# A change to a kernel

A Trainium2 kernel in raw Bass. Each change is traced through the code before it is run; then its result is given, and at the end why.

## The inputs

From the reference program:

~~~python
D_MODEL = 1024
BATCH = 1
SEQ = 512
DEPTH = 1
CTX_LEN = 256
GRID_W = 64
N_MIXERS = 3
CHUNK = 64
Q_BLOCK = 128
EPS = 1e-6
GDN_HEADS = 8
GDN_DK = D_MODEL // GDN_HEADS
GDN_DV = D_MODEL // GDN_HEADS
GDN_CONV = 5
GDN_IN = 2 * GDN_HEADS * GDN_DK + 2 * GDN_HEADS * GDN_DV + 4 * GDN_HEADS
MLSTM_HEADS = 8
MLSTM_DQK = D_MODEL // (2 * MLSTM_HEADS)
MLSTM_DV = D_MODEL // MLSTM_HEADS
MLSTM_IN = 2 * MLSTM_HEADS * MLSTM_DQK + 2 * MLSTM_HEADS * MLSTM_DV + 4 * MLSTM_HEADS
ATTN_HEADS = 8
ATTN_KV_HEADS = 2
ATTN_GROUP = ATTN_HEADS // ATTN_KV_HEADS
ATTN_DH = D_MODEL // ATTN_HEADS
ATTN_IN = (ATTN_HEADS + 2 * ATTN_KV_HEADS) * ATTN_DH
ROPE_THETA = 10000.0
FFN_DIM = ((8 * D_MODEL // 3 + 127) // 128) * 128
FFN_CONV = 3
F32 = jnp.float32
DEPTH_2 = 2
MEM_LEN = 256
MASK_VALUE = -1e30
TINY = 1e-30
A_HEADS = 8
A_NOPE = 64
A_ROPE = 32
A_V = 64
A_Q_RANK = 384
A_KV_RANK = 256
A_QBLOCK = 128
B_HEADS = 8
B_DK = 128
B_DV = 64
B_CHUNK = 16
C_HEADS = 8
C_KV_HEADS = 2
def setup_inputs(seed=0):
    out = dict(first_inputs(seed))
    for name, value in second_inputs(seed + 1).items():
        if name != "x":
            out[name + "_2"] = value
    return out
def setup_inputs(seed=0):
    import zlib
    import numpy as np
    out = dict(_drawn_inputs(seed))
    spreads = {}
    factors = {'c_ctx': 3.87,
     'norm1_g': 5.922,
     'norm2_g': 5.338,
     'ffn_conv_b': 8.0,
     'gdn_norm_g': 8.0,
     'a_gq_2': 8.0,
     'a_gkv_2': 8.0,
     'b_gout_2': 6.671,
     'c_sink_2': 8.0,
     'g_x_2': 8.0,
     'g_mem_2': 8.0,
     'g_ffn_2': 2.676,
     'g_final_2': 2.821}
    for name, (base, spread) in spreads.items():
        noise = np.random.default_rng([zlib.crc32(name.encode()), seed]).standard_normal(out[name].shape)
        drawn = base * np.exp(spread * noise) if base else spread * noise
        out[name] = jnp.asarray(drawn.astype(out[name].dtype))
    for name, factor in factors.items():
        out[name] = (out[name] * factor).astype(out[name].dtype)
    return out
~~~

## The kernel

This version passes the check below. Parts that the changes do not touch are left out, as marked.

~~~python
import math
import numpy as np
import concourse.mybir as mybir
F32 = mybir.dt.float32
F32R = mybir.dt.float32r
ALU = mybir.AluOpType
ACT = mybir.ActivationFunctionType
AXX = mybir.AxisListType.X
EPS = 1e-6
BL = 1024
NRAW = 4
NHI = 3
FF = 2816
WIN_COLS = {}
_o = 0
for _n, _w in (("cq", 384), ("ckv", 256), ("kr", 32), ("bq", 1024), ("bff", 1024), ("bfb", 1024), ("bi", 512),
               ("bg", 512), ("q", 512), ("k", 128), ("v", 128), ("ga", 1024), ("gb", 1024), ("gc", 1024)):
    WIN_COLS[_n] = _o
    _o += _w
def const_table():
    i = np.arange(128)
    cols = {}
    parts = []
    def add(name, a):
        cols[name] = (sum(p.shape[1] for p in parts), a.shape[1])
        parts.append(np.ascontiguousarray(a, np.float32))
# ... lines 27 to 51 left out
def level_table():
    i = np.arange(128)
    r, c = i[:, None], i[None, :]
    out = []
    for d in range(2):
        for b in (1, 2, 4, 8, 16, 32, 64):
            pair = (r // (2 * b)) == (c // (2 * b))
            low = pair & ((r // b) % 2 == 1) & ((c // b) % 2 == 0)
            m = low if d == 0 else low.T
            out.append(np.where(m, -1.0, 0.0))
    return np.concatenate(out, 1).astype(np.float32)
# ... lines 63 to 75 left out
def vec_specs():
    specs = [("c", 8), ("c_ctx", 8), ("b_mod", 48), ("n1", 8), ("n2", 8), ("gconv", 120), ("fconv", 66), ("fcb", 22),
             ("gng", 1), ("fin1", 8), ("dtb", 16), ("alog", 16), ("blb", 32), ("fin2", 8), ("mem_relb", 8)]
    for l in range(2):
        specs += [(f"gmix{l}", 8), (f"gq{l}", 3), (f"gkv{l}", 2), (f"gout{l}", 1), (f"gx{l}", 8), (f"gmem{l}", 8),
                  (f"gffn{l}", 8), (f"sink{l}", 8)]
    cols, o = {}, 0
    for n, w in specs:
        cols[n] = (o, w)
        o += w
    return cols, o
def pack_vectors(a):
    cols, n = vec_specs()
    out = np.zeros((128, n), np.float32)
    def put(name, v):
        o, w = cols[name]
        out[:v.shape[0], o:o + w] = v
    def fold(v):
        return np.asarray(v).reshape(-1, 128).T
# ... lines 95 to 111 left out
    for l in range(2):
# ... lines 113 to 115 left out
        put(f"gout{l}", np.tile(np.asarray(a["b_gout_2"][l]), 2)[:, None])
# ... lines 117 to 121 left out
def pack_weights(a, plan, nblk):
    out = np.zeros((nblk, 128, BL), np.float32)
    for blk, off, (name, l, r0, cols), n in plan:
        w = np.asarray(a[name])[l] if l is not None else np.asarray(a[name])
        out[blk, :, off:off + n] = (w[r0:r0 + 128] if isinstance(r0, int) else w[r0])[:, cols]
    return out
class Eng:
    def __init__(self, sem):
        self.sem, self.n, self.q, self.seen = sem, 0, [], {}
    def wait(self, *toks):
        for t in toks:
            if t is None:
                continue
            if isinstance(t, list):
                self.wait(*t)
                continue
            sem, v = t
            key = id(sem)
            if self.seen.get(key, 0) < v:
                self.seen[key] = v
                self.q.append(("w", sem, v))
    def do(self, fn, *toks):
        self.wait(*toks)
        self.n += 1
        self.q.append(["i", fn, True])
        return (self.sem, self.n)
    def quiet(self, fn, *toks):
        self.wait(*toks)
        self.q.append(["i", fn, False])
    def mark(self):
        for it in reversed(self.q):
            if it[0] == "i":
                if not it[2]:
                    it[2] = True
                    self.n += 1
                return (self.sem, self.n)
        return None
    def emit(self, e):
        for it in self.q:
            if it[0] == "w":
                e.wait_ge(it[1], it[2])
            elif it[0] == "d":
                it[1](e).then_inc(it[2], 16)
            else:
                ins = it[1](e)
                if it[2]:
                    ins.then_inc(self.sem, 1)
class Slot:
    def __init__(self, ap):
        self.ap, self.free, self.held = ap, [], False
class Ring:
    def __init__(self, slots):
        self.slots, self.i = slots, 0
    def get(self):
        while True:
            s = self.slots[self.i % len(self.slots)]
            self.i += 1
            if not s.held:
                return s
    def hold(self):
        s = self.get()
        s.held = True
        return s
class Tile:
    pass
def bc4(ap, n=4):
    p, w = ap.shape
    return ap.unsqueeze(1).broadcast_to([p, n, w])
def bcl(ap, w):
    p, n = ap.shape
    return ap.unsqueeze(2).broadcast_to([p, n, w])
class Prog:
    def __init__(self, nc, ctx, d):
        self.nc, self.ctx, self.d = nc, ctx, d
        S = lambda n: ctx.enter_context(nc.semaphore(n))
        self.pe, self.act, self.dve, self.pool, self.sp = (Eng(S(f"s_{n}")) for n in ("pe", "act", "dve", "pool", "sp"))
        self.nsb = 0
        self.base = ((nc.sbuf_base + 63) // 64) * 64
        self.banks = Ring([Slot(ctx.enter_context(nc.psum_tensor(f"ps{i}", [128, 512], F32))[:, :]) for i in range(8)])
# ... lines 201 to 203 left out
        self.n_st = 0
        self.wsem = [S(f"s_w{i}") for i in range(NRAW)]
        self.ccols, _ = const_table()
        self.vcols, self.nv = vec_specs()
        nconst = sum(w for _, w in self.ccols.values())
        o = 0
        self.CON = self.sb("con", o, [128, nconst])
        o += nconst
        self.VEC = self.sb("vec", o, [128, self.nv])
        o += self.nv
        self.MISC = o
# ... lines 215 to 220 left out
        self.RAWO = o
        o += NRAW * BL
        self.HIO = o
        o += NHI * BL
        self.WORK = o
        self.END = (nc.sbuf_usable_end - self.base) // 4
        self.raw = self.sb("wraw", self.RAWO, [128, NRAW, BL])
        self.wlo = self.sb("wlo", self.RAWO, [128, NRAW, BL], F32R)
        self.whi = self.sb("whi", self.HIO, [128, NHI, BL], F32R)
        self.x = self.sb("x", self.X, [128, 8, 512])
# ... lines 231 to 234 left out
    def sb(self, name, off, shape, dt=F32):
        self.nsb += 1
        n = 1
        for s in shape[1:]:
            n *= s
        if hasattr(self, "END"):
            assert off + n <= self.END, (name, off, n, self.END)
        t = self.nc.alloc_sbuf_tensor_at(f"{name}_{self.nsb}", shape, dt, offset=self.base + 4 * off, align_bytes=4)
        return t[tuple(slice(None) for _ in shape)]
    def con(self, name):
        o, w = self.ccols[name]
        return self.CON[:, o:o + w]
    def vec(self, name):
        o, w = self.vcols[name]
        return self.VEC[:, o:o + w]
    def all(self):
        return [self.pe.mark(), self.act.mark(), self.dve.mark(), self.pool.mark()] + self.io
    def a(self, out, in_, func, *toks, bias=0.0, scale=1.0, acc=None):
        if acc is None:
            return self.act.do(lambda e: e.activation(out, in_, func, bias=bias, scale=scale), *toks)
        return self.act.do(lambda e: e.activation(out, in_, func, bias=bias, scale=scale, accum_out=acc), *toks)
    def tt(self, eng, out, a, b, op, *toks):
        return eng.do(lambda e: e.tensor_tensor(out, a, b, op), *toks)
    def ts(self, eng, out, a, s1, op0, *toks, s2=None, op1=None):
        if op1 is None:
            return eng.do(lambda e: e.tensor_scalar(out, a, s1, None, op0), *toks)
        return eng.do(lambda e: e.tensor_scalar(out, a, s1, s2, op0, op1), *toks)
    def stt(self, out, a, s, op0, b, op1, *toks):
        return self.dve.do(lambda e: e.scalar_tensor_tensor(out=out, in0=a, scalar=s, in1=b, op0=op0, op1=op1), *toks)
    def cp(self, eng, out, a, *toks):
        if eng is self.act:
            return self.a(out, a, ACT.Copy, *toks)
        return eng.do(lambda e: e.tensor_copy(out, a), *toks)
    def mm(self, out, lhsT, rhs, start, stop, *toks, skip=False):
        self.pe.quiet(lambda e: e.matmul(out, lhsT, rhs, start=start, stop=stop, skip_group_check=skip), *toks)
    def tr(self, out, in_, *toks):
        k = in_.shape[0]
        idn = self.con("id")[0:k, 0:k]
        self.pe.quiet(lambda e: e.transpose(out, in_, idn), *toks)
    def load(self, out, in_, *toks):
        self.sp.wait(*toks)
        sem = self.ctx.enter_context(self.nc.semaphore(f"s_ld{self.n_ld}"))
        self.n_ld += 1
        self.sp.q.append(("d", lambda e: e.dma_start(out, in_), sem))
        return (sem, 16)
    def store(self, out, in_, *toks):
        self.sp.wait(*toks)
        self.sp.q.append(("d", lambda e: e.dma_start(out, in_), self.s_st))
        self.n_st += 16
        return (self.s_st, self.n_st)
    def _issue(self, b):
        s = b % NRAW
        self.sp.wait(self.pe_done.get(b - NRAW))
        dst = self.raw[:, s, :]
        self.sp.q.append(("d", lambda e: e.dma_start(dst, self.wd[b]), self.wsem[s]))
        self.dmat[b] = (self.wsem[s], 16 * (b // NRAW + 1))
    def _split(self, b):
        hi, raw, lo = self.whi[:, b % NHI, :], self.raw[:, b % NRAW, :], self.wlo[:, b % NRAW, :]
        t = self.a(hi, raw, ACT.Copy, self.dmat[b], self.pe_done.get(b - NHI))
        t2 = self.tt(self.dve, lo, raw, hi.bitcast(F32), ALU.subtract, t, self.dmat[b])
        self.splitt[b] = [t, t2]
    def take(self, key, n):
        if self.off + n > BL:
            if self.blk < 0:
                for b in range(NRAW):
                    self._issue(b)
                self._split(0)
                self._split(1)
                self.blk = 0
            else:
                self.pe_done[self.blk] = self.pe.mark()
                self.blk += 1
                self._issue(self.blk + NRAW - 1)
                self._split(self.blk + 1)
            self.off = 0
        t = Tile()
        t.hi = self.whi[:, self.blk % NHI, self.off:self.off + n]
        t.lo = self.wlo[:, self.blk % NRAW, self.off:self.off + n]
        t.toks = self.splitt[self.blk]
        self.plan.append((self.blk, self.off, key, n))
        self.off += n
        return t
    def proj(self, keys, rhs, *toks, kt=None):
        nk = len(keys)
        for k, key in enumerate(keys):
            w = self.take(key, 128)
            for out, his, los in rhs:
                self.mm(out, w.hi, his[k], k == 0, False, w.toks, *toks, kt and kt[k])
                self.mm(out, w.hi, los[k], False, False)
                self.mm(out, w.lo, his[k], False, k == nk - 1)
        return self.pe.mark()
    def projT(self, keys, n, outs, his, los, *toks, kt=None):
        nk = len(keys)
        for k, key in enumerate(keys):
            w = self.take(key, n)
            for c, (out, first) in enumerate(outs):
                h, l = his[k][:, c * 128:(c + 1) * 128], los[k][:, c * 128:(c + 1) * 128]
                self.mm(out, h, w.hi, k == 0 and first, False, w.toks, *toks, kt and kt[k], skip=True)
                self.mm(out, l, w.hi, False, False, skip=True)
                self.mm(out, h, w.lo, False, k == nk - 1, skip=True)
        return self.pe.mark()
    def rroot(self, out, tmp, src, scale, *toks):
        n = out.shape[1]
        t = self.ts(self.dve, tmp, src, scale, ALU.mult, *toks, s2=EPS, op1=ALU.add)
        return self.tt(self.pool, out, tmp, self.con("mhalf")[:, 0:n], ALU.pow, t), t
    def rms(self, *a, **kw):
        return self.finish(self.rms_steps(*a, **kw))
    def finish(self, g):
        while True:
            try:
                next(g)
            except StopIteration as e:
                return e.value
    def rms_steps(self, xs, T, D, gains, dst, sq, *toks, shifts=None, pre=None, late=None):
        P, nk, nt = self, len(xs), T // 128
        ts = [pre]
        if pre is None:
            ts = []
            for k in range(nk):
                if k % 2 == 0:
                    ts.append(P.a(sq[k], xs[k], ACT.Square, *toks))
                else:
                    ts.append(P.tt(P.dve, sq[k], xs[k], xs[k], ALU.mult, *toks))
            yield
        b = P.banks.get()
        for c in range(nt):
            for k in range(len(ts)):
                P.mm(b.ap[:, c:c + 1], sq[k][:, c * 128:(c + 1) * 128], P.con("ones")[:, 0:1], k == 0, k == len(ts) - 1,
                     ts[k], b.free)
        tp = P.pe.mark()
        sm = P.sml.get()
        r, te = P.rroot(sm.ap[:, 0:nt], sm.ap[:, 8:8 + nt], b.ap[:, 0:nt], 1.0 / D, tp, sm.free)
        b.free = [te]
        yield
        b = P.banks.get()
        for c in range(nt):
            P.mm(b.ap[:, c * 128:(c + 1) * 128], sm.ap[:, c:c + 1].broadcast_to([128, 128]), P.con("id"), True, True,
                 r, b.free)
        tp = P.pe.mark()
        sm.free = [tp]
        outs, last = [None] * nk, None
        vs = {}
        for k in range(nk + 1):
            if k < nk:
                g = gains[:, k:k + 1]
                s = None if dst[0] == "f32" else P.tmp.get()
                v = dst[1][k] if s is None else s.ap[:, 0:T]
                last = P.stt(v, xs[k], g, ALU.mult, b.ap[:, 0:T], ALU.mult, tp, s and s.free, late, *toks)
                vs[k] = s, v, last
                outs[k] = [last]
            if k == 0 or dst[0] == "f32":
                continue
            s, v, tv = vs[k - 1]
            hi, lo = dst[1][k - 1], dst[2][k - 1]
            if shifts is None:
                t1 = P.a(hi, v, ACT.Copy, tv, tp)
                t2 = P.tt(P.dve if k % 2 else P.pool, lo, v, hi.bitcast(F32), ALU.subtract, t1, tv)
            else:
                sh = shifts[:, k - 1:k]
                t1 = P.a(hi, v, ACT.Identity, tv, tp, bias=sh)
                t2 = P.stt(lo, v, sh, ALU.add, hi.bitcast(F32), ALU.subtract, t1, tv)
            s.free = [t1, t2]
            outs[k - 1] = [t1, t2]
        b.free = [last]
        return outs
    def squares(self, border, off=None):
        o = self.WORK if off is None else off
        self.acc = self.sb("acc", o, [128, 512])
        self.accs = Ring([Slot(self.sb("accs", o + 512 + 512 * i, [128, 512])) for i in range(2)])
        self.acct = None
        self.accb = border
    def square(self, j, t):
        P = self
        if j == 0:
            P.acct = P.a(P.acc, P.x[:, j, :], ACT.Square, t, P.accb)
            return
        s = P.accs.get()
        t1 = P.a(s.ap, P.x[:, j, :], ACT.Square, t, s.free, P.accb)
        P.acct = P.tt(P.dve, P.acc, P.acc, s.ap, ALU.add, t1, P.acct)
        s.free = [P.acct]
    def split(self, hi, lo, src, *toks, eng=None):
        t1 = self.a(hi, src, ACT.Copy, *toks)
        t2 = self.tt(eng or self.dve, lo, src, hi.bitcast(F32), ALU.subtract, t1, *toks)
        return [t1, t2]
    def setup(self):
        P, d = self, self.d
        t = [P.load(P.CON, d["consts"]), P.load(P.VEC, d["vecs"]), P.load(P.x, d["xT"])]
        P.lvl = P.sb("lvl", P.BIAS, [128, 14, 128])
        t.append(P.load(P.lvl, d["levels"].rearrange("p (a b) -> p a b", b=128)))
        P.t0 = t
        m = P.MISC
        P.modv = P.sb("modv", m, [128, 48, 2])
        P.gain = P.sb("gain", m + 96, [128, 4, 8])
        P.svec = P.sb("svec", m + 144, [128, 8, 2])
        P.shi = P.sb("shi", m + 160, [128, 8, 2], F32R)
        P.slo = P.sb("slo", m + 176, [128, 8, 2], F32R)
        P.lb = P.sb("lb", m + 192, [128, 2, 2, 2, 8])
        P.lbt = P.sb("lbt", m + 256, [128, 6, 16])
        P.sml = Ring([Slot(P.sb("sml", m + 384 + 64 * i, [128, 64])) for i in range(8)])
        P.ps = P.sb("pst", m + 896, [128, 256])
        for e in (P.pe, P.act, P.dve, P.pool):
            e.wait(t)
    def mod_group(self, g):
        P = self
        b = P.banks.get()
        for k in range(8):
            w = P.take(("w_mod", 0, k * 128, slice(g * 512, g * 512 + 512)), 512)
            P.mm(b.ap[0:2, :], P.shi[:, k, :], w.hi, k == 0, False, w.toks, b.free, P.t_s)
            P.mm(b.ap[0:2, :], P.slo[:, k, :], w.hi, False, False)
            P.mm(b.ap[0:2, :], P.shi[:, k, :], w.lo, False, k == 7)
        row = P.mrow.get()
        t = P.cp(P.act, row.ap, b.ap[0:2, :], P.pe.mark(), row.free)
        b.free = [t]
        yield
        b = P.banks.get()
        for c in range(4):
            P.tr(b.ap[:, 2 * c:2 * c + 2], row.ap[:, c * 128:c * 128 + 128], t, b.free)
        tp = P.pe.mark()
        row.free = [tp]
        t = P.tt(P.dve, P.modv[:, 4 * g:4 * g + 4, :], b.ap[:, 0:8].rearrange("p (c v) -> p c v", v=2),
                 bcl(P.vec("b_mod")[:, 4 * g:4 * g + 4], 2), ALU.add, tp)
        b.free = [t]
        P.t_mod = t
    def block1(self):
        P, d = self, self.d
        W = P.WORK
        P.setup()
        cc = P.VEC[:, P.vcols["c"][0]:P.vcols["c"][0] + 16].rearrange("p (v k) -> p k v", v=2)
        t = P.a(P.svec, cc, ACT.Sigmoid)
        t = P.tt(P.dve, P.svec, P.svec, cc, ALU.mult, t)
        P.t_s = P.split(P.shi, P.slo, P.svec, t)
        HHI = P.sb("hhi", W, [128, 8, 512], F32R)
        HLO = P.sb("hlo", W + 4096, [128, 8, 512], F32R)
        HSQ = P.sb("hsq", W, [128, 8, 512])
        CHI = P.sb("chi", W + 8192, [128, 8, 256], F32R)
        CLO = P.sb("clo", W + 10240, [128, 8, 256], F32R)
        CSQ = P.sb("csq", W + 8192, [128, 8, 256])
        QT = P.sb("qt", W + 12288, [128, 4, 512])
        KT = P.sb("kt", W + 14336, [128, 4, 768])
        KM = P.sb("km", W + 17408, [128, 6, 512])
        VM = P.sb("vm", W + 20480, [128, 6, 512])
        SS = P.sb("ss", W + 23552, [128, 2, 512])
        G = W + 24576
        bar = P.sb("bar", G, [128, 6, 2, 2, 8])
        beta = P.sb("beta", G + 192, [128, 6, 2, 8])
        gg = P.sb("gg", G + 288, [128, 6, 2, 8])
        tmpa = P.sb("tmpa", G + 384, [128, 6, 2, 8])
        tmpb = P.sb("tmpb", G + 480, [128, 6, 2, 8])
        ex = P.sb("ex", G + 576, [128, 3, 6, 2, 8])
        nbe = P.sb("nbe", G + 864, [128, 6, 2, 8])
        ea = P.sb("ea", G + 960, [128, 2, 8])
        U = W + 25600
        P.tmp = Ring([Slot(P.sb("tmp", U + 4096 + 512 * i, [128, 512])) for i in range(4)])
        CT = P.sb("ctxt", U, [128, 8, 256])
        OT = P.sb("ot", P.X, [128, 8, 512])
        tc = P.load(CT, d["ctxT"])
        ks = range(8)
        P.mrow = Ring([Slot(P.sb("mrow", W + 12288 + 512 * i, [2, 512])) for i in range(2)])
        tg = []
        norms = [P.rms_steps([CT[:, k, :] for k in ks], 256, 1024, P.gain[:, 1, :],
                             ("split", [CHI[:, k, :] for k in ks], [CLO[:, k, :] for k in ks]),
                             [CSQ[:, k, :] for k in ks], tc, shifts=P.modv[:, 0:8, 1], late=tg),
                 P.rms_steps([P.x[:, k, :] for k in ks], 512, 1024, P.gain[:, 0, :],
                             ("split", [HHI[:, k, :] for k in ks], [HLO[:, k, :] for k in ks]),
                             [HSQ[:, k, :] for k in ks], shifts=P.modv[:, 0:8, 0], late=tg)]
        old = None
        for j in range(4):
            g = P.mod_group(j)
            next(g)
            if old is not None:
                next(old, None)
            if j < 2:
                next(norms[1 - j])
            else:
                next(norms[3 - j])
            old = g
        next(old, None)
        g1 = P.vec("n1")
        tg += [P.stt(P.gain[:, v, :], P.modv[:, 8:16, v], 1.0, ALU.add, g1, ALU.mult, P.t_mod) for v in range(2)]
        kl, kc = (P.finish(g) for g in norms[::-1])
        lat = ([HHI[:, k, :] for k in ks], [HLO[:, k, :] for k in ks])
        ctx = ([CHI[:, k, :] for k in ks], [CLO[:, k, :] for k in ks])
        th = [kl, kc]
        kt = [kl[k] + kc[k] for k in ks]
        hi6 = lambda n, k: (CHI[:, k, n * 128:n * 128 + 128], CLO[:, k, n * 128:n * 128 + 128]) if n < 2 else (
            HHI[:, k, (n - 2) * 128:(n - 1) * 128], HLO[:, k, (n - 2) * 128:(n - 1) * 128])
        def steps():
            b = P.banks.get()
            for k in ks:
                w = P.take(("gdn_w_in", 0, k * 128, slice(4096, 4128)), 32)
                for n in range(6):
                    h, l = hi6(n, k)
                    o = b.ap[:, n * 32:n * 32 + 32]
                    P.mm(o, h, w.hi, k == 0 and n == 0, False, w.toks, b.free, th, skip=True)
                    P.mm(o, l, w.hi, False, False, skip=True)
                    P.mm(o, h, w.lo, False, k == 7, skip=True)
            t = P.cp(P.dve, bar.rearrange("p a b c d -> p (a b c d)"), b.ap[:, 0:192], P.pe.mark())
            b.free = [t]
            dtb = P.vec("dtb").rearrange("p (a b) -> p a b", a=2)
            alog = P.vec("alog").rearrange("p (a b) -> p a b", a=2)
            te = P.a(ea, alog, ACT.Exp)
            tb, ta = [], []
            for n in range(6):
                tb.append(P.a(beta[:, n], bar[:, n, :, 0, :], ACT.Sigmoid, t))
                ta.append(P.tt(P.dve, tmpa[:, n], bar[:, n, :, 1, :], dtb, ALU.add, t))
            fl = lambda x: x.rearrange("p a b c -> p (a b c)")
            t1 = P.ts(P.dve, fl(tmpb), fl(tmpa), -1.0, ALU.mult, ta)
            t1 = P.tt(P.dve, fl(tmpb), fl(tmpb), fl(tmpa), ALU.min, t1)
            t1 = P.a(fl(tmpb), fl(tmpb), ACT.Exp, t1)
            t1 = P.a(fl(tmpb), fl(tmpb), ACT.Ln, t1, bias=P.con("ones")[:, 0:1])
            t1 = P.stt(fl(tmpa), fl(tmpa), 0.0, ALU.max, fl(tmpb), ALU.add, t1)
            tg = [P.stt(gg[:, n], tmpa[:, n], -1.0, ALU.mult, ea, ALU.mult, t1, te) for n in range(6)]
            b = P.banks.get()
            bv = b.ap[:, 0:288].rearrange("p (k n d h) -> p k n d h", k=3, n=6, d=2)
            for kind in range(3):
                for n in range(6):
                    for dd in range(2):
                        m = (("inc1", "inc0"), ("str0", "str1"), ("ones", "ones"))[kind][dd]
                        P.mm(bv[:, kind, n, dd, :], P.con(m), gg[:, n, dd, :], True, True, tg, b.free)
            t = P.a(ex.rearrange("p k n d h -> p (k n d h)"), b.ap[:, 0:288], ACT.Exp, P.pe.mark())
            b.free = [t]
            return [P.stt(fl(nbe), fl(ex[:, 0]), -1.0, ALU.mult, fl(beta), ALU.mult, t, tb), t]
        def wkey(col):
            return [("gdn_w_in", 0, k * 128, slice(col, col + 128)) for k in ks]
        P.mrow = Ring([Slot(P.sb("mrow", U + 5432 + 512 * i, [2, 512])) for i in range(2)])
        def mods():
            for j in range(4, 12):
                yield from P.mod_group(j)
        mod_steps = mods()
        for hg in range(2):
# ... lines 565 to 571 left out
            def chunk(kind, i, hg=hg, zb=zb, ac=ac, sg=sg, border=border):
                c = {"q": 0, "k": 8, "v": 16}[kind] + hg * 4 + i
                bl = P.banks.get()
                rhs = [(bl.ap, *lat)]
                if kind != "q":
                    bc = P.banks.get()
                    rhs.append((bc.ap[:, 0:256], *ctx))
                    tp = P.proj(wkey(c * 128), rhs, bl.free, bc.free, kt=kt)
                else:
                    tp = P.proj(wkey(c * 128), rhs, bl.free, kt=kl)
                next(mod_steps, None)
                z = zb.get()
                t1 = P.cp(P.act, z.ap[:, 262:774], bl.ap, tp, z.free)
                bl.free = [t1]
                off, n = 260, 512
                if kind != "q":
                    t1 = P.cp(P.act, z.ap[:, 2:258], bc.ap[:, 0:256], tp)
                    bc.free = [t1]
                    off, n = 0, 772
                a, s = ac.get(), sg.get()
# ... lines 592 to 643 left out
            def tr6(dst, i, src, toks):
                for m0, mn in ((0, 4), (4, 2)):
                    b = P.banks.get()
                    for m in range(mn):
                        P.tr(b.ap[:, m * 128:m * 128 + 128], src(m0 + m), toks, b.free)
                    t = P.cp(P.act, dst[:, m0:m0 + mn, i * 128:i * 128 + 128],
                             b.ap[:, 0:mn * 128].rearrange("p (a b) -> p a b", b=128), P.pe.mark())
                    b.free = [t]
            live = []
            for kind, i in [(k, i) for k in "qkv" for i in range(4)]:
                g = chunk(kind, i)
                next(g)
                live = [x for x in live if next(x, 0) is None] + [g]
                if (hg, kind, i) == (0, "q", 3):
                    t_dec = steps()
            while live:
                live = [x for x in live if next(x, 0) is None]
            self.gdn_scan(hg, U, QT, KT, KM, VM, SS, gg, beta, ex, nbe, OT, t_dec)
        border = P.all()
        tx = None
        YHI = P.sb("yhi", W + 12288, [128, 8, 512], F32R)
        YLO = P.sb("ylo", W + 16384, [128, 8, 512], F32R)
        SQ = P.sb("osq", U, [128, 8, 512])
# ... lines 667 to 670 left out
        ts = [P.a(SQ[:, h, :], OT[:, h, :], ACT.Square, border) if h % 2 else
              P.tt(P.dve, SQ[:, h, :], OT[:, h, :], OT[:, h, :], ALU.mult, border) for h in ks]
        for h in ks:
            for c in range(4):
# ... lines 675 to 678 left out
        b.free = [te]
# ... lines 680 to 700 left out
        sm.free = [P.pe.mark()]
# ... lines 702 to 711 left out
        tg = P.stt(P.gain[:, 2, :], P.modv[:, 32:40, 0], 1.0, ALU.add, P.vec("n2"), ALU.mult, P.t_mod)
        P.tmp = Ring([Slot(P.sb("tmp", W + 8192 + 512 * i, [128, 512])) for i in range(3)])
        FH = P.sb("fh", W, [128, 8, 512], F32R)
        FL = P.sb("fl", W + 4096, [128, 8, 512], F32R)
        kt = P.rms([P.x[:, k, :] for k in ks], 512, 1024, P.gain[:, 2, :],
                   ("split", [FH[:, k, :] for k in ks], [FL[:, k, :] for k in ks]),
                   [P.acc], border, tg, shifts=P.modv[:, 24:32, 0], pre=P.acct)
        hh = ([FH[:, k, :] for k in ks], [FL[:, k, :] for k in ks])
        th = [x for y in kt for x in y]
        GH = P.sb("gh", W + 9728, [128, 11, 512], F32R)
        GL = P.sb("gl", W + 15360, [128, 11, 512], F32R)
# ... lines 723 to 768 left out
    def norm_x(self, gain, pre=True):
        P, W = self, self.WORK
        border = P.all()
        xs = [P.x[:, k, :] for k in range(8)]
        t = P.rms(xs, 512, 1024, P.vec(gain), ("f32", xs), [P.acc], border, pre=P.acct)
        P.squares(border, W + 1536)
        for j in range(8):
            P.square(j, t[j])
    def gdn_scan(self, hg, U, QT, KT, KM, VM, SS, gg, beta, ex, nbe, OT, t_dec):
        P = self
        sl = [[P.sb(f"u{d}{i}", U + (d * 8 + i) * 512, [128, 512]) for i in range(8)] for d in range(2)]
        v4 = lambda ap: ap.rearrange("p (a b) -> p a b", b=128)
        H = lambda ap, h: ap[:, h * 128:h * 128 + 128]
# ... lines 782 to 785 left out
        for s in range(6):
# ... lines 787 to 790 left out
            GU, ED, EQ, PP, AT, XX, YY, PT = ([sl[d][i] for d in range(2)] for i in range(8))
            AA, VV, RR, VN, VD, BV = GU, ED, GU, PP, AT, XX
# ... lines 793 to 865 left out
            for d in range(2):
                n = ns[d]
                S = SS[:, d, :]
# ... lines 869 to 912 left out
    def block2(self):
        P, W = self, self.WORK
        border = P.all()
        OH = P.sb("oh", W + 4096, [128, 512])
        LN = P.sb("ln", W + 4608, [8, 512])
# ... lines 918 to 921 left out
        b.free = [t]
        line = P.nc.dram_tensor("bias_lines", (8, 128, 512), F32, kind="Internal").ap()
        t = P.store(line, LN.unsqueeze(1).broadcast_to([8, 128, 512]), t)
        P.io = [t]
        P.bias = P.sb("bias", P.BIAS, [128, 8, 384])
        rows = line.rearrange("h i x -> h (i x)")[:, 127:127 + 128 * 511]
        P.t_bias = P.load(P.bias, rows.rearrange("h (i x) -> i h x", x=511)[:, :, 0:384], t, border)
        bl = P.vec("blb").rearrange("p (d l h) -> p d l h", d=2, l=2)
        L = [P.lbt[:, i, :].rearrange("p (d h) -> p d h", d=2) for i in range(6)]
# ... lines 931 to 943 left out
        P.t_lb = [P.ts(P.dve, P.lb[:, 1, l], P.lb[:, 0, l], -1.0, ALU.mult, t, t3, s2=1.0, op1=ALU.add) for l in range(2)]
# ... lines 945 to 947 left out
    def win(self, l, name, i):
        o = WIN_COLS[name] + i * 128
        return [("w_in_2", l, k * 128, slice(o, o + 128)) for k in range(8)]
    def layer(self, l):
        P, W = self, self.WORK
        ks = range(8)
        P.HH = P.sb("hh", W, [128, 8, 512], F32R)
        P.HL = P.sb("hl", W + 4096, [128, 8, 512], F32R)
        P.h = ([P.HH[:, k, :] for k in ks], [P.HL[:, k, :] for k in ks])
        P.norm_h(f"gmix{l}")
        Y = {}
# ... lines 959 to 971 left out
    def norm_h(self, gain):
        P, W = self, self.WORK
        border = P.all()
        P.tmp = Ring([Slot(P.sb("tmp", W + 20480 + 512 * i, [128, 512])) for i in range(4)])
        P.kt = P.rms([P.x[:, k, :] for k in range(8)], 512, 1024, P.vec(gain), ("split", *P.h), [P.acc], border, pre=P.acct)
        P.t_h = [x for y in P.kt for x in y]
    def soft_exp(self, p, s, c, scale, sm, tok, *more, extra=None):
        P = self
        mx, ng, su = (sm[:, 8 * i + c:8 * i + c + 1] for i in range(3))
        t = P.dve.do(lambda e: e.reduce_max(mx, s, AXX), tok, *more)
        if extra is not None:
            t = P.ts(P.dve, ng, mx, extra, ALU.max, t, s2=-scale, op1=ALU.mult)
        else:
            t = P.ts(P.dve, ng, mx, -scale, ALU.mult, t)
        return P.a(p, s, ACT.Exp, t, bias=ng, scale=scale, acc=su)
    def soft_norm(self, ps, sm, te, extra=None):
        P, n = self, len(ps)
        ng, su, re = (sm[:, 8 * i:8 * i + n] for i in range(1, 4))
        t = te
        if extra is not None:
            t = P.a(re, ng, ACT.Exp, te, bias=extra)
            t = P.tt(P.dve, su, su, re, ALU.add, t)
        t = P.dve.do(lambda e: e.reciprocal(re, su), t)
        return [P.ts(P.pool if c % 2 else P.dve, ps[c], ps[c], re[:, c:c + 1], ALU.mult, t, te[c]) for c in range(n)]
    def heads(self, gs):
        old = None
        for g in list(gs) + [None]:
            for step in range(2):
                if g is not None:
                    next(g)
                if old is not None:
                    next(old, None)
            old = g
    def mla(self, l, Y):
        P, W = self, self.WORK
        border = P.all()
        M = W + 20480
        CQ = P.sb("cq", M, [128, 3, 512])
        CK = P.sb("ck", M + 1536, [128, 2, 512])
        QH = P.sb("cqh", M + 2560, [128, 3, 512], F32R)
        QL = P.sb("cql", M + 4096, [128, 3, 512], F32R)
        KH = P.sb("ckh", M + 5632, [128, 2, 512], F32R)
        KL = P.sb("ckl", M + 6656, [128, 2, 512], F32R)
        Q = P.sb("q", M + 7680, [128, 8, 512])
        KR = P.sb("kr", M + 11776, [128, 512])
        P.tmp = Ring([Slot(P.sb("tmp", M + 12288 + 512 * i, [128, 512])) for i in range(2)])
        KK = P.sb("kk", W + 12288, [128, 8, 512])
        V = P.sb("v", W + 16384, [128, 4, 512])
        rope = P.con("rope")
        def evac(bank, out, tp):
            t = P.cp(P.act, out, bank.ap, tp, border)
            bank.free = [t]
            return t
# ... lines 1025 to 1043 left out
        def roped(out, bank, tp, *toks):
            s = P.tmp.get()
            t1 = P.tt(P.dve, s.ap[64:96, :], bank.ap[96:128, :], rope[96:128, :], ALU.mult, tp, s.free, border)
            t2 = P.tt(P.dve, out, bank.ap[64:96, :], rope[64:96, :], ALU.mult, tp, border, *toks)
            t = P.tt(P.dve, out, out, s.ap[64:96, :], ALU.add, t1, t2)
            s.free = [t]
            return t
        trk = roped(KR[64:96, :], bkr, tkr)
        bkr.free = [trk]
# ... lines 1053 to 1067 left out
        tp = P.projT([("a_wukv_2", l, k * 128, cols) for k in range(2)], 512, [(b.ap, True) for b in vb],
                     [KH[:, k, :] for k in range(2)], [KL[:, k, :] for k in range(2)], [b.free for b in vb], kt=tkv)
# ... lines 1070 to 1081 left out
        after = P.pe.mark()
# ... lines 1083 to 1120 left out
        P.heads(head(h) for h in range(8))
    def hgrn(self, l, Y):
        P, W = self, self.WORK
        border = P.all()
        M = W + 16384
        O = P.sb("ob", W + 12288, [128, 4, 512])
        VT = P.sb("vt", M, [128, 4, 512])
        VX = P.sb("vx", M + 2048, [128, 4, 64, 8])
# ... lines 1129 to 1143 left out
        to = [None] * 4
        def values():
            vb = [P.banks.get() for _ in range(4)]
            o = WIN_COLS["bi"]
            tp = P.projT([("w_in_2", l, k * 128, slice(o, o + 512)) for k in ks8], 512, [(b.ap, True) for b in vb],
                         P.h[0], P.h[1], [b.free for b in vb], kt=P.kt)
            tv = []
            for c, b in enumerate(vb):
                t = P.cp(P.act, VT[:, c, :], b.ap, tp, border)
                b.free = [t]
                tv.append(t)
            return tv
        def spread(h):
            return [P.tt(P.pool, VX[:, c], bcl(VT[:, c, h * 64:h * 64 + 64], 8), bc4(P.con("blk"), 64), ALU.mult,
                         tv, xf[0]) for c in range(4)]
# ... lines 1159 to 1171 left out
        def gates(i):
            u, b, tp = units[i], units[i].b, units[i].tp
            A, B = u.ab.ap
            u.ta = P.a(A, b.ap, ACT.Sigmoid, tp, u.ab.free, border)
            u.tb = P.a(B, b.ap, ACT.Sigmoid, tp, scale=-1.0)
            b.free = [u.ta, u.tb]
        def logs(i):
            u, (h, dd) = units[i], divmod(i, 2)
            A, C = u.ab.ap[0], u.cd.ap[0]
            lb, ml = P.lb[:, 0, l, dd, h:h + 1], P.lb[:, 1, l, dd, h:h + 1]
            t = P.ts(P.dve, A, A, ml, ALU.mult, u.ta, P.t_lb, s2=lb, op1=ALU.add)
            t1 = P.ts(P.dve, C, A, 1e-30, ALU.max, t, u.cd.free, border, s2=C2, op1=ALU.mult)
            t1 = P.ts(P.dve, C, C, 1.0, ALU.min, t1)
            t = P.ts(P.dve, A, A, 1.0 / C2, ALU.max, t)
            u.tl = [t, t1]
        def lns(i):
            u = units[i]
            A, C = u.ab.ap[0], u.cd.ap[0]
            u.tl = [P.a(C, C, ACT.Ln, u.tl), P.a(A, A, ACT.Ln, u.tl)]
# ... lines 1191 to 1210 left out
        def keys(i):
            u, (h, dd) = units[i], divmod(i, 2)
            B, ml = u.ab.ap[1], P.lb[:, 1, l, dd, h:h + 1]
            u.tki = P.stt(u.e.ap, B, ml, ALU.mult, u.e.ap, ALU.mult, u.te, u.tb)
            u.tke = P.stt(u.f.ap, B, ml, ALU.mult, u.f.ap, ALU.mult, u.tf, u.tb)
# ... lines 1216 to 1251 left out
        def running(i):
            u = units[i]
            v, r, tu = u.u.ap, u.r, u.tu
            u.ts = P.dve.do(lambda e: e.tensor_tensor_scan(v[:, r], d0.ap[:, r], v[:, r], 0.0, ALU.mult, ALU.add), tu)
            d0.free = [u.ts]
        def outputs(i):
            u, (h, dd) = units[i], divmod(i, 2)
            A, B = u.ab.ap
# ... lines 1260 to 1279 left out
        tg = []
        def gate(i):
            b = P.banks.get()
            tp = P.proj(P.win(l, "bg", i), [(b.ap, *P.h)], b.free, kt=P.kt)
            t = P.a(G4[:, i, :], b.ap, ACT.Sigmoid, tp, units[12 + i // 2].ab.free)
            t = P.tt(P.dve, G4[:, i, :], b.ap, G4[:, i, :], ALU.mult, t)
            b.free = [t]
            tg.append(t)
# ... lines 1288 to 1317 left out
        SQ = P.sb("hsq", M, [128, 4, 512])
# ... lines 1319 to 1328 left out
        b.free = [te]
# ... lines 1330 to 1332 left out
        sm.free = tx
# ... lines 1334 to 1343 left out
    def window(self, l, Y):
        P, W = self, self.WORK
        border = P.all()
        M = W + 20480
        Q = P.sb("wq", M, [128, 4, 512])
        K = P.sb("wk", M + 2048, [128, 512])
        V = P.sb("wv", M + 2560, [128, 4, 128])
# ... lines 1351 to 1362 left out
        tp = P.proj(P.win(l, "k", 0), [(b.ap, *P.h)], b.free, kt=P.kt)
        tk = P.cp(P.act, K, b.ap, tp, border)
        b.free = [tk]
        b = P.banks.get()
        o = WIN_COLS["v"]
        tp = P.projT([("w_in_2", l, k * 128, slice(o, o + 128)) for k in ks8], 128,
                     [(b.ap[:, c * 128:c * 128 + 128], c == 0) for c in range(4)], P.h[0], P.h[1], b.free, kt=P.kt)
        tv = P.cp(P.act, V.rearrange("p a b -> p (a b)"), b.ap, tp, border)
        b.free = [tv]
# ... lines 1372 to 1420 left out
        P.heads(head(c, e) for c in range(4) for e in range(2))
    def merge(self, l, Y):
        P, W = self, self.WORK
        border = P.all()
        M = W + 20480
        MH = P.sb("mh", M, [128, 8, 512], F32R)
        ML = P.sb("ml", M + 4096, [128, 8, 512], F32R)
# ... lines 1428 to 1454 left out
    def out(self, l, name, YH, YL, ty, nk=8, r0=0, last=True):
        P = self
        P.squares(P.pe.mark())
        for j in ks8:
            b = P.banks.get()
            tp = P.proj([(name, l, (r0 + k) * 128, slice(j * 128, j * 128 + 128)) for k in range(nk)],
                        [(b.ap, [YH[:, k, :] for k in range(nk)], [YL[:, k, :] for k in range(nk)])], b.free, ty)
            t = P.tt(P.dve, P.x[:, j, :], P.x[:, j, :], b.ap, ALU.add, tp, P.t_h)
            b.free = [t]
            if last:
                P.square(j, t)
    def cross(self, l):
        P, W = self, self.WORK
        border = P.all()
        B = W + 8192
        Q = P.sb("xq", B, [128, 8, 512])
        MH = P.sb("xmh", B + 4096, [128, 8, 256], F32R)
        ML = P.sb("xml", B + 6144, [128, 8, 256], F32R)
        K = P.sb("xk", B + 8192, [128, 8, 256])
        V = P.sb("xv", B + 10240, [128, 2, 1024])
        OH = P.sb("xoh", B + 12288, [128, 8, 512], F32R)
        OL = P.sb("xol", B + 16384, [128, 8, 512], F32R)
        R = B + 20480
        MF = P.sb("xmf", R, [128, 8, 256])
        MS = P.sb("xms", R + 2048, [128, 8, 256])
        pr = Ring([Slot(P.sb("xp", R + 1024 * i, [128, 4, 256])) for i in range(2)])
        qr = Ring([Slot(P.sb("xt", R + 2048 + 1024 * i, [128, 2, 512])) for i in range(2)])
        P.tmp = Ring([Slot(P.sb("tmp", R + 4096 + 512 * i, [128, 512])) for i in range(2)])
        tm = P.load(MF, P.d["memT"], border)
        tq = []
        for j in ks8:
# ... lines 1486 to 1513 left out
        def head(h):
# ... lines 1515 to 1529 left out
            for m in range(2):
                b = P.banks.get()
                for c in range(4):
                    P.tr(b.ap[:, c * 128:c * 128 + 128], p.ap[:, c, m * 128:m * 128 + 128], tps, b.free)
                t = P.cp(P.act if m else P.dve, q.ap[:, m, :], b.ap, P.pe.mark(), q.free, tn)
                b.free = [t]
# ... lines 1536 to 1547 left out
        P.heads(head(h) for h in range(4))
        P.out(l, "x_wo_2", OH, OL, ty)
    def swiglu(self, l):
        P, W = self, self.WORK
        border = P.all()
        GH = P.sb("gh", W + 8192, [128, 11, 512], F32R)
        GL = P.sb("gl", W + 13824, [128, 11, 512], F32R)
# ... lines 1555 to 1557 left out
        for half in range(2):
            tg = []
            wfree = P.all()
            for f in range(11):
# ... lines 1562 to 1570 left out
                t = P.tt(P.dve, v.ap, s.ap, b3.ap, ALU.mult, tp, t, v.free, border)
                b3.free = [t]
                s.free = [t]
                t2 = P.split(GH[:, f, :], GL[:, f, :], v.ap, t, wfree, eng=P.pool)
                v.free = t2
                tg += t2
            P.out(l, "f_w2_2", GH, GL, tg, 11, half * 11, half == 1)
ks8 = range(8)
def build(nc, ctx, d, stop=None):
    P = Prog(nc, ctx, d)
    if stop == 3:
        P.setup()
        P.squares(None)
        for j in range(8):
            P.square(j, None)
    else:
        P.block1()
    if stop != 1:
        try:
            P.block2()
        except StopIteration:
            pass
    P.store(d["out"], P.x, P.all())
    P.sp.wait((P.s_st, P.n_st))
    P.sp.wait([(s, 16 * len([b for b in P.dmat if b % NRAW == i])) for i, s in enumerate(P.wsem)])
    nblk = max(P.dmat) + 1
    P.wd = nc.dram_tensor("weights", (nblk, 128, BL), F32, kind="ExternalInput").ap()
    block = ctx.enter_context(nc.Block())
    block.sync(P.sp.emit)
    block.scalar(P.act.emit)
# ... lines 1601 to 1604 left out
def feat(v):
    v = np.asarray(v)
    return np.ascontiguousarray(v.T.reshape(8, 128, v.shape[0]).transpose(1, 0, 2).reshape(128, -1))
def prepare(nc, ctx, inputs, stop=None):
    arrays = {
        "consts": const_table()[1], "levels": level_table(), "buckets": bucket_table(), "vecs": pack_vectors(inputs),
        "xT": feat(inputs["x"][0]), "ctxT": feat(inputs["ctx"][0]), "memT": feat(inputs["mem_2"][0]),
    }
    d = {n: nc.dram_tensor(n, v.shape, F32, kind="ExternalInput").ap() for n, v in arrays.items()}
    for n, t in (("xT", 512), ("ctxT", 256), ("memT", 256)):
        d[n] = d[n].rearrange("p (k t) -> p k t", t=t)
    d["out"] = nc.dram_tensor("out", (128, 8, 512), F32, kind="ExternalOutput").ap()
    if stop == 4:
        d["halt"], stop = True, 3
    plan, nblk = build(nc, ctx, d, stop)
    arrays["weights"] = pack_weights(inputs, plan, nblk)
    return arrays
def kernel(**inputs):
    from contextlib import ExitStack
    import concourse.bacc as bacc
    from concourse.bass_utils import run_bass_kernel_spmd
    nc = bacc.Bacc("TRN2", target_bir_lowering=False, num_devices=1)
    with ExitStack() as ctx:
        arrays = prepare(nc, ctx, inputs)
    r = run_bass_kernel_spmd(nc, [arrays], core_ids=[0])
    out = r.results[0]["out"]
    return np.ascontiguousarray(out.transpose(2, 1, 0).reshape(1, 512, 1024))
~~~

## The check

Each version is built for the chip and then run in the instruction-level simulator with its race detector on. The run must end, and the outputs must be finite and agree with the reference within bounds. A version can fail by a data race, a semaphore race, a deadlock, NaN or inf, wrong values, a read of memory that it has not written, or a refusal by the build. The simulator fills memory that was never written with NaN and refuses most reads of bytes that still belong to an earlier tile.

## Change 1, to the kernel above

~~~diff
--- before.py
+++ after.py
@@ -296,8 +296,6 @@
     def take(self, key, n):
         if self.off + n > BL:
             if self.blk < 0:
-                for b in range(NRAW):
-                    self._issue(b)
                 self._split(0)
                 self._split(1)
                 self.blk = 0
@@ -416,12 +414,13 @@
         t1 = self.a(hi, src, ACT.Copy, *toks)
         t2 = self.tt(eng or self.dve, lo, src, hi.bitcast(F32), ALU.subtract, t1, *toks)
         return [t1, t2]
-    def setup(self):
+    def setup(self, ct=None):
         P, d = self, self.d
-        t = [P.load(P.CON, d["consts"]), P.load(P.VEC, d["vecs"]), P.load(P.x, d["xT"])]
         P.lvl = P.sb("lvl", P.BIAS, [128, 14, 128])
-        t.append(P.load(P.lvl, d["levels"].rearrange("p (a b) -> p a b", b=128)))
-        P.t0 = t
+        t = [P.load(P.VEC, d["vecs"])]
+        for b in range(NRAW):
+            P._issue(b)
+        t.append(P.load(P.CON, d["consts"]))
         m = P.MISC
         P.modv = P.sb("modv", m, [128, 48, 2])
         P.gain = P.sb("gain", m + 96, [128, 4, 8])
@@ -434,6 +433,10 @@
         P.ps = P.sb("pst", m + 896, [128, 256])
         for e in (P.pe, P.act, P.dve, P.pool):
             e.wait(t)
+        if ct is not None:
+            P.t_ct = P.load(ct, d["ctxT"])
+        P.t_x = P.load(P.x, d["xT"])
+        P.t_lvl = P.load(P.lvl, d["levels"].rearrange("p (a b) -> p a b", b=128))
     def mod_group(self, g):
         P = self
         b = P.banks.get()
@@ -458,7 +461,7 @@
     def block1(self):
         P, d = self, self.d
         W = P.WORK
-        P.setup()
+        P.setup(P.sb("ctxt", W + 25600, [128, 8, 256]))
         cc = P.VEC[:, P.vcols["c"][0]:P.vcols["c"][0] + 16].rearrange("p (v k) -> p k v", v=2)
         t = P.a(P.svec, cc, ACT.Sigmoid)
         t = P.tt(P.dve, P.svec, P.svec, cc, ALU.mult, t)
@@ -487,16 +490,15 @@
         P.tmp = Ring([Slot(P.sb("tmp", U + 4096 + 512 * i, [128, 512])) for i in range(4)])
         CT = P.sb("ctxt", U, [128, 8, 256])
         OT = P.sb("ot", P.X, [128, 8, 512])
-        tc = P.load(CT, d["ctxT"])
         ks = range(8)
         P.mrow = Ring([Slot(P.sb("mrow", W + 12288 + 512 * i, [2, 512])) for i in range(2)])
         tg = []
         norms = [P.rms_steps([CT[:, k, :] for k in ks], 256, 1024, P.gain[:, 1, :],
                              ("split", [CHI[:, k, :] for k in ks], [CLO[:, k, :] for k in ks]),
-                             [CSQ[:, k, :] for k in ks], tc, shifts=P.modv[:, 0:8, 1], late=tg),
+                             [CSQ[:, k, :] for k in ks], P.t_ct, shifts=P.modv[:, 0:8, 1], late=tg),
                  P.rms_steps([P.x[:, k, :] for k in ks], 512, 1024, P.gain[:, 0, :],
                              ("split", [HHI[:, k, :] for k in ks], [HLO[:, k, :] for k in ks]),
-                             [HSQ[:, k, :] for k in ks], shifts=P.modv[:, 0:8, 0], late=tg)]
+                             [HSQ[:, k, :] for k in ks], P.t_x, shifts=P.modv[:, 0:8, 0], late=tg)]
         old = None
         for j in range(4):
             g = P.mod_group(j)
@@ -511,6 +513,8 @@
         next(old, None)
         g1 = P.vec("n1")
         tg += [P.stt(P.gain[:, v, :], P.modv[:, 8:16, v], 1.0, ALU.add, g1, ALU.mult, P.t_mod) for v in range(2)]
+        for e in (P.pe, P.act, P.dve, P.pool):
+            e.wait(P.t_x, P.t_lvl)
         kl, kc = (P.finish(g) for g in norms[::-1])
         lat = ([HHI[:, k, :] for k in ks], [HLO[:, k, :] for k in ks])
         ctx = ([CHI[:, k, :] for k in ks], [CLO[:, k, :] for k in ks])
@@ -519,15 +523,20 @@
         hi6 = lambda n, k: (CHI[:, k, n * 128:n * 128 + 128], CLO[:, k, n * 128:n * 128 + 128]) if n < 2 else (
             HHI[:, k, (n - 2) * 128:(n - 1) * 128], HLO[:, k, (n - 2) * 128:(n - 1) * 128])
         def steps():
-            b = P.banks.get()
+            bl, bc = P.banks.get(), P.banks.get()
             for k in ks:
                 w = P.take(("gdn_w_in", 0, k * 128, slice(4096, 4128)), 32)
-                for n in range(6):
-                    h, l = hi6(n, k)
-                    o = b.ap[:, n * 32:n * 32 + 32]
-                    P.mm(o, h, w.hi, k == 0 and n == 0, False, w.toks, b.free, th, skip=True)
-                    P.mm(o, l, w.hi, False, False, skip=True)
-                    P.mm(o, h, w.lo, False, k == 7, skip=True)
+                for out, (his, los) in ((bl.ap[0:32, :], lat), (bc.ap[0:32, 0:256], ctx)):
+                    P.mm(out, w.hi, his[k], k == 0, False, w.toks, bl.free, bc.free, kt[k])
+                    P.mm(out, w.hi, los[k], False, False)
+                    P.mm(out, w.lo, his[k], False, k == 7)
+            tp = P.pe.mark()
+            row = P.sb("barow", U + 6456, [32, 768])
+            t = [P.cp(P.act, row[:, 0:256], bc.ap[0:32, 0:256], tp), P.cp(P.dve, row[:, 256:768], bl.ap[0:32, :], tp)]
+            bl.free = bc.free = t
+            b = P.banks.get()
+            for n in range(6):
+                P.tr(b.ap[:, n * 32:n * 32 + 32], row[:, n * 128:n * 128 + 128], t, b.free)
             t = P.cp(P.dve, bar.rearrange("p a b c d -> p (a b c d)"), b.ap[:, 0:192], P.pe.mark())
             b.free = [t]
             dtb = P.vec("dtb").rearrange("p (a b) -> p a b", a=2)
@@ -1580,9 +1589,9 @@
     P = Prog(nc, ctx, d)
     if stop == 3:
         P.setup()
-        P.squares(None)
+        P.squares(P.t_lvl)
         for j in range(8):
-            P.square(j, None)
+            P.square(j, [P.t_x, P.t_lvl])
     else:
         P.block1()
     if stop != 1:
~~~

### Trace

1. The hunks.
- `take`: the four `_issue(b)` calls leave the first-block branch; touches `raw`, `wsem[0..3]`, `dmat`.
- `setup(ct)`: SP order becomes VEC, weight blocks 0..3, CON. `lvl` is allocated earlier.
- End of `setup`: loads of ct, x, lvl come after the all-engine wait, with tokens `t_ct`, `t_x`, `t_lvl`. `P.t0` is gone.
- `block1`: a second tensor "ctxt" at `W + 25600` is the load target; `P.load(CT, ...)` is removed; the norms take `P.t_ct`, `P.t_x`.
- All four engines wait on `t_x`, `t_lvl` before the norms finish.
- `steps()`: two banks, outputs `[32, 512]` and `[32, 256]`, new SBUF `barow` at `U + 6456`, six transposes into a third bank.
- `build`: only the `stop == 3` path, not taken by `kernel`.

2. Weight issue. `_issue(b)` for b = 0..3 waits on `pe_done.get(b - 4)`, which is None, and sets `dmat[b] = (wsem[b], 16)`. The first `take` runs `_split(0)` and `_split(1)`, which wait on `self.dmat[b]`. At blk = 1, `_issue(4)` waits on `pe_done[0]` and gives (wsem[0], 32). The counts are unchanged. `self.wd` is read inside the lambda at emit time. The creation of `pe_done` and `dmat` and any reader of `P.t0` lie in lines left out; no printed line reads `t0`.

3. Loads. Each `load` opens its own semaphore `s_ld{n}`; five loads before, five now. Does a reader lose its wait? VEC and CON are in `t`, which all four engines wait on. `norms[1]` squares `P.x` at j = 0 with `toks = (P.t_x,)` on ACT and DVE. `norms[0]` squares CT at j = 1 with `P.t_ct`, and the later `P.stt(v, xs[k], ..., late, *toks)` carries the token again. The printed lines show no reader of `lvl` before the new `e.wait(P.t_x, P.t_lvl)`, which precedes `gdn_scan`.

4. Two names for the context bytes. The DMA writes the tensor made in the `P.setup(...)` call; the norm reads `CT = P.sb("ctxt", U, [128, 8, 256])` with `U = W + 25600`. Offset, shape and dtype agree, so the bytes read are the bytes written, after `t_ct`. Is the read refused because the name differs (`ctxt_{nsb}` twice)? Tensors are placed by `alloc_sbuf_tensor_at` at fixed offsets, and bytes are shared across names elsewhere: `_split` writes `wlo` from `raw` on the same bytes, and `OT` is declared at `P.X` over `x`. Those readers read under the writer's name, though, while CT is never written under its own name. The Trainium skill does not say how the simulator tracks aliased tensors. If it stores or owns bytes per tensor, the first `P.a(sq[0], xs[0], ACT.Square, P.t_ct)` reads a tensor that nothing wrote. This remains open.

5. New matmuls. `lhsT = w.hi` is [128, 32], `rhs = his[k]` is [128, 512] or [128, 256]; outputs are 32 partitions, one bank each. `start` is `k == 0` on the first matmul of each bank, `stop` at `k == 7`; the groups are in different banks, so neither clears the other's written-bits. Waits: `w.toks`, both `free` lists, `kt[k] = kl[k] + kc[k]`. The three products hi·hi, hi·lo, lo·hi match `proj`. The takes are unchanged at 8 × 32 columns.

6. Evacuation. ACT reads `bc`, DVE reads `bl`, both after `tp`; different banks, disjoint columns of `row`. `bl.free = bc.free = t` holds both tokens. Layout: columns 0:256 context, 256:768 latent, so n = 0, 1 are context blocks and n = 2..5 latent, as in `hi6`. Each `tr` takes [32, 128] with `id[0:32, 0:32]` and writes [128, 32] at columns 0..31 up to 160..191, after `t` and `b.free`. Nothing accumulates. The copy into `bar` waits on `P.pe.mark()`. The values match the old layout.

7. Placement of `barow`. It covers words U+6456..U+7223 on partitions 0..31. `mrow` is at U+5432 and U+5944, ending at U+6456, so it is adjacent and clear. `P.tmp` covers U+4096..U+6143, also clear. `gdn_scan` reaches U+8192, so the END assert holds. The buffers `zb`, `ac`, `sg` are placed in lines 565 to 571, left out. Printed bounds: z is at least 774 wide and the convolution length is 772. The odd offset 5432 for `mrow`, used while chunks are live, fits buffers that end below it, with `mrow` placed after them; this is consistent, not proven.

8. Earlier and later users of those words. For hg = 0 no printed line touches U+6456..7223 before `steps()`. The copies into `row` carry only `tp`, which suffices where there is no earlier user. Later: `sl[1][4]` (AT, d = 1) is U+6144..6655, `sl[1][5]` (XX) U+6656..7167, `sl[1][6]` (YY) from U+7168. All overlap `barow`. Can a scan write overtake the transposes that read it? `steps()` runs after chunk (0, "q", 3); eight more chunks follow. Their ACT copies wait on `tp` marks of later matmuls. The Trainium skill ("TensorE: Matmul & The Clock Gate") states that matmuls start and end in program order and that a transpose is a matmul, so those marks cover the six transposes. DVE waits on the transposes directly in the `bar` copy. Pool is covered if the scan waits on `t_dec` or a border; lines 782 to 785 are left out. The same slots overlap `mrow`, which is in use later than `barow`, so whatever entry wait protects it falls after the transposes.

9. Bank ring. `steps()` now takes four banks instead of two, which shifts the rotation by two. Can `get()` return a bank whose `free` is not yet set? In `chunk`, `bl.free` and `bc.free` are set right after the copies, before any yield that the printed lines show. A `mod_group` sets `b.free = [t]` before its `yield`. Inside `steps()` each bank is released before the ring could wrap: 4 of 8. Banks held across yields in lines 592 to 643 are not visible; a q chunk takes few banks per trip, so a wrap of eight within a live window needs a long hold without `hold()`.

10. Engine neighbours. The DVE copy has one PSUM input at partition 0 and one SBUF output; the two-SBUF-input hang does not apply. The ACT copy from PSUM writes fp32 to SBUF. All new waits point at earlier instructions or at SP loads that wait on nothing, so no cycle forms. SP issues ct, x and lvl before `_issue(4)`, the first SP instruction that waits on PE.

11. Weighing. Semaphore counts, accumulation flags, layout and waits close on printed lines. The riskiest new access is the read of CT under a name the DMA did not write (step 4). Its order is closed by `P.t_ct` in `toks`, and its address by `U = W + 25600`. It would occur on every schedule and early, at j = 1, so it ranks first if names are tracked. The check refuses most reads of bytes that still belong to an earlier tile, and here the bytes were last written as the earlier "ctxt" tensor and are read through a later one with no write between. That description matches this read. The overlap of `barow` with unseen buffers ranks second, as a possible race. The forecast is a refusal of the CT read.

Verdict before the run: it reads memory that it has not written, or goes out of bounds (chance of passing: 42 in 100).

### Result

The version read memory that it had not written, or went out of bounds.

~~~text
RuntimeError: Attempt to read data for sbuf tensor ctxt_48_96 (id: 53) accessed memory that's potentially conflicting with
  - ctxt_7_55 (line 242, 
~~~

## Trying a fix

Step 4 found this fault. The read is of `ctxt_48_96`, the later `CT`; the conflicting `ctxt_7_55` is the tensor made in the `P.setup(...)` call and loaded there. The message is cut after it. One handle must serve load and norm. No other printed load has this slip.

~~~diff
--- before.py
+++ after.py
@@ -462,5 +462,6 @@
         P, d = self, self.d
         W = P.WORK
-        P.setup(P.sb("ctxt", W + 25600, [128, 8, 256]))
+        CT = P.sb("ctxt", W + 25600, [128, 8, 256])
+        P.setup(CT)
         cc = P.VEC[:, P.vcols["c"][0]:P.vcols["c"][0] + 16].rearrange("p (v k) -> p k v", v=2)
         t = P.a(P.svec, cc, ACT.Sigmoid)
@@ -489,5 +490,4 @@
         U = W + 25600
         P.tmp = Ring([Slot(P.sb("tmp", U + 4096 + 512 * i, [128, 512])) for i in range(4)])
-        CT = P.sb("ctxt", U, [128, 8, 256])
         OT = P.sb("ot", P.X, [128, 8, 512])
         ks = range(8)
~~~

The DMA and the norm now use one `CT`, and `P.t_ct` still orders the reads; no address or semaphore count changes. The early load of the context stays. What remains is what the refusal hid: `barow` at `U + 6456` may meet left-out chunk buffers, the bank ring turns by two more, and a left-out reader may need an earlier wait. The neighbouring `mrow` end makes the placement look deliberate, so a pass is likely. Chance of passing: 86 in 100.

The patched version passed the check.

The run confirms that one `CT` for load and norm meets the refusal, and that nothing it hid fails the check; the patched version was not run on a chip. The patch only quiets the check: addresses, waits and program stay as before. It gives up nothing of the change. The forecast's worries about `barow` and a later reader rest on left-out lines. `barow` and the four-bank `steps()` passed only together with the rest.

## Why change 1 failed

The deciding rule comes from the stated check and the message: most reads are refused while the bytes still belong to an earlier tensor, whatever wait precedes them. Before the change, the same CT line was safe because `tc = P.load(CT, d["ctxT"])` wrote under that name.

By the code only the checker objects: both tensors sit at `self.base + 4 * off` with equal `off`, and the read waits on `P.t_ct` (not run on a chip).

The trace in hindsight. Step 4 raised the cause but left it open; step 11 ranked it first from the check's rule. The message settles the doubt: the simulator tracks ownership per tensor.

Step 8 is false in "The same slots overlap `mrow`": `mrow` ends at U+6455, so of the three slots named there only AT (U+6144..6655) overlaps it; XX (from U+6656) and YY (from U+7168) do not.

Steps 2, 3, 7, 8 and 9 rested partly on left-out lines. The second suspicion, a race on `barow`, did not appear: the patched version keeps `barow` and the four-bank `steps()` unchanged and passes, which clears them in the simulator only.

To carry over. When a load is hoisted into an earlier function in a kernel that places SBUF tensors at fixed offsets, check that the DMA target and the later reader are the same tensor object. Most reads through a second allocation at the same offset are refused by the simulator while the bytes were last written under the first one, even with the right wait; a write under the reader's own name in between would also meet the rule.
